# A change to a kernel

A Trainium2 kernel in raw Bass. Each change is traced through the code before it is run; then its result is given, and at the end why.

## The inputs

From the reference program:

~~~python
D_MODEL = 1024
BATCH = 1
SEQ = 256
DEPTH = 1
CTX_LEN = 256
GRID_W = 64
D_MIX = 1024
HEAD_DIM = 64
N_Q_HEADS = 8
N_KV_HEADS = 2
Q_PER_KV = N_Q_HEADS // N_KV_HEADS
D_ATTN = N_Q_HEADS * HEAD_DIM
D_KV = N_KV_HEADS * HEAD_DIM
N_GM_GROUPS = 8
GM_GROUP_DIM = 64
D_GM = N_GM_GROUPS * GM_GROUP_DIM
CHUNK = 128
Q_BLOCK = 128
D_IN = D_ATTN + 2 * D_KV + 2 * D_GM
ROPE_THETA = 10000.0
N_EXPERTS = 16
CAPACITY_FACTOR = 2
EXPERT_FF = 2048
EPS = 1e-6
DEPTH_2 = 2
QBLOCK = 128
WINDOW = 128
MLA_HEADS = D_MODEL // 128
MLA_Q_RANK = D_MODEL // 4
MLA_KV_RANK = D_MODEL // 8
MLA_NOPE = 64
MLA_ROPE = 32
MLA_V = 64
SWA_HEADS = D_MODEL // 128
SWA_KV_HEADS = SWA_HEADS // 4
SWA_HEAD_DIM = 64
FOX_HEADS = D_MODEL // 64
FOX_HEAD_DIM = 64
FOX_WIDTH = FOX_HEADS * FOX_HEAD_DIM
FORGET_BIAS_INIT = 2.0
EVEN_WIDTH = MLA_HEADS * MLA_V + SWA_HEADS * SWA_HEAD_DIM
ODD_SPLITS = (FOX_WIDTH, FOX_WIDTH, FOX_WIDTH, FOX_HEADS, FOX_WIDTH)
N_EVEN = (DEPTH_2 + 1) // 2
def setup_inputs(seed=0):
    out = dict(first_inputs(seed))
    for name, value in second_inputs(seed + 1).items():
        if name != "x":
            out[name + "_2"] = value
    return out
def setup_inputs(seed=0):
    import zlib
    import numpy as np
    out = dict(_drawn_inputs(seed))
    spreads = {}
    factors = {'q_gain': 8.0,
     'k_gain': 8.0,
     'v_gain': 3.978,
     'b_s': 4.162,
     'e_g_in_2': 3.283,
     'e_g_q_a_2': 8.0,
     'e_g_kv_a_2': 5.902,
     'e_sinks_2': 16.164,
     'o_g_in_2': 8.0,
     'o_b_f_2': 8.0}
    for name, (base, spread) in spreads.items():
        noise = np.random.default_rng([zlib.crc32(name.encode()), seed]).standard_normal(out[name].shape)
        drawn = base * np.exp(spread * noise) if base else spread * noise
        out[name] = __import__('jax').numpy.asarray(drawn.astype(out[name].dtype))
    for name, factor in factors.items():
        out[name] = (out[name] * factor).astype(out[name].dtype)
    return out
~~~

## The kernel

This version passes the check below. Parts that the changes do not touch are left out, as marked.

~~~python
from contextlib import ExitStack
import numpy as np
import concourse.bass as bass
from concourse import mybir
F32 = mybir.dt.float32
I32 = mybir.dt.int32
F32R = mybir.dt.float32r
ACT = mybir.ActivationFunctionType
ALU = mybir.AluOpType
AX = mybir.AxisListType
P = 128
D = 1024
T = 256
E = 16
# ... lines 15 to 22 left out
K_ID, K_TRI, K_CM, K_DIST, K_ONE, K_COS, K_SIN, K_IOTA, K_SLOT, K_INV, K_HALF, K_Q, K_END = np.cumsum(
# ... lines 24 to 35 left out
    tok = np.arange(T)
# ... lines 37 to 48 left out
    def wait(self, *tokens):
        for t in tokens:
            if t is None:
                continue
            if isinstance(t, list):
                self.wait(*t)
                continue
            sem, value = t
            if self.seen.get(id(sem), 0) < value:
                self.seen[id(sem)] = value
                self.ops.append(lambda e, s=sem, v=value: e.wait_ge(s, v))
    def do(self, fn, *after, mark=True):
        self.wait(*after)
        if mark:
            self.count += 1
            self.ops.append(lambda e: fn(e).then_inc(self.sem, 1))
            return (self.sem, self.count)
        self.ops.append(fn)
# ... lines 67 to 76 left out
def body(ctx, nc, A, kin, out):
# ... lines 78 to 89 left out
    PS = ctx.enter_context(nc.psum_tensor("PS", [P, 8, 512], F32))
    def sb(name, *shape, dt=F32):
        return ctx.enter_context(nc.sbuf_tensor(name, [P, *shape], dt))
    KC = sb("KC", K_END)
    ident = KC[:, K_ID:K_ID + 128]
# ... lines 95 to 111 left out
    RT = sb("RT", 59)
    bm = sb("bm", 3, 512)
    mrow = bm
# ... lines 115 to 122 left out
    S = sb("S", SC)
    SR = nc.alloc_sbuf_tensor_at("SR", [P, SC], F32R, offset=nc.sbuf_base - 4 * SC)
    def regr(off, *shape):
        return reg(off, *shape, of=SR)
    def reg(off, *shape, of=S):
        n = int(np.prod(shape))
        assert off + n <= SC, (off, n)
        v = of[:, off:off + n]
        if len(shape) > 1:
            names = "abcd"[:len(shape)]
            v = v.rearrange("p (" + " ".join(names) + ") -> p " + " ".join(names),
                            **{k: s for k, s in zip(names, shape)})
        return v
# ... lines 136 to 145 left out
    free = {b: [] for b in range(8)}
    turn = {}
    def bank(group):
        i = turn.get(group, 0)
        while free[group[i % len(group)]] is None and i < turn.get(group, 0) + len(group):
            i += 1
        turn[group] = i + 1
        b = group[i % len(group)]
        assert free[b] is not None, f"bank {b} still held"
        t, free[b] = free[b], None
        return b, t
    ALL6 = (0, 1, 2, 3, 4, 5)
# ... lines 158 to 196 left out
    def weight(key):
        dst, tok = place[key]
        pe.wait(tok)
        return dst
    def split_steps(key, eng):
        dst, tok = place[key]
        hi, lo = second[key]
        k = hi.shape[1]
        step = max(1, k // 4)
        hb = second_before[key][1]
        ready[key] = [None] * k
        def piece(c):
            t1 = act.do(lambda e: e.activation(hi[:, c:c + step, :], dst[:, c:c + step, :], ACT.Copy),
                        tok, t_used[hb] if hb is not None and hb != key else None)
            t2 = eng.do(lambda e: e.tensor_tensor(lo[:, c:c + step, :], dst[:, c:c + step, :],
                                                  hi[:, c:c + step, :].bitcast(F32), ALU.subtract), t1)
            for n in range(c, c + step):
                ready[key][n] = t2
        return [lambda c=c: piece(c) for c in range(0, k, step)]
    def split(key, eng):
        for piece in split_steps(key, eng):
            piece()
    def ahead(key, eng):
        n = order.index(key) + 2
        if n < len(order):
            split(order[n], eng)
            if order[n] == ("qup",):
                split(("kvup",), eng)
    def passes(key, h, kk, wc, hc, swap=False):
# ... lines 226 to 269 left out
    def ring_loads():
        for n, (dst, src, s, before) in enumerate(pending):
            sp.wait(t_used[before] if before is not None else None)
# ... lines 273 to 279 left out
    XC = reg(6144, 2, D)
# ... lines 281 to 304 left out
    def transposes(group, pieces, after, parts=P):
        b, fr = bank(group)
        pe.wait(fr, after)
        for i, in_ in enumerate(pieces):
            tok = pe.do(lambda e, i=i, in_=in_, b=b: e.transpose(PS[0:parts, b, 128 * i:128 * i + 128], in_, ident),
                        mark=i == len(pieces) - 1)
        return b, tok
    ev = [0]
    def evac(dst, src, *after):
        ev[0] += 1
        if ev[0] % 2:
            return dve.do(lambda e: e.tensor_copy(dst, src), *after)
        return act.do(lambda e: e.activation(dst, src, ACT.Copy), *after)
    pe.wait(t_k)
    b, fr = bank(ALL6)
    tok = pe.do(lambda e: e.transpose(PS[:, 0, 0:59], R[0:59, :], ident[0:59, 0:59]), t_r)
    t_rt = dve.do(lambda e: e.tensor_copy(RT[:], PS[:, 0, 0:59]), tok)
    free[b] = [t_rt]
# ... lines 323 to 325 left out
    c_gmix, c_gffn, c_ge, c_go = [RT[:, 8 * i:8 * i + 8] for i in (2, 3, 4, 5)]
    c_bs, c_qa, c_kva = RT[:, 48:56], RT[:, 56:58], RT[:, 58:59]
    t_mcol = {}
    t_mrow = {}
    def modulation_steps(G):
        held = []
        def step(k):
            if k == 0:
                b, fr = bank(ALL6)
# ... lines 335 to 338 left out
            for kk in range(2):
                for j in range(4):
                    tok = pe.do(lambda e, w=w, k=k, kk=kk, j=j, b=b: e.matmul(
                        PS[32 * j:32 * j + 32, b, :], cvec[:, 2 * k + kk, :], w[:, kk, 512 * j:512 * j + 512],
                        start=(k == 0 and kk == 0), stop=(k == 3 and kk == 1)), mark=(kk == 1 and j == 3))
            t_used[("mod", G, k)] = tok
            if k == 3:
                t = dve.do(lambda e: e.tensor_tensor(mrow[:, G, :], PS[:, b, :], bm[:, G, :], ALU.add), tok, t_bm, t_bm0)
                free[b] = [t]
                t_mrow[G] = t
# ... lines 349 to 352 left out
    def modulation_cols(G):
        b, tok = transposes(ALL6, [mrow[:, G, 128 * s:128 * s + 128] for s in range(4)], t_mrow[G])
        t_mcol[G] = dve.do(lambda e: e.tensor_copy(
            mcol[:, G, :, :, :], PS[:, b, :].rearrange("p (s j r) -> p s j r", s=4, r=32)[:, :, :, 0:2]),
                           tok)
        free[b] = [t_mcol[G]]
    def mvec(G, unit0, r):
        return mcol[:, G, :, unit0:unit0 + 2, r].rearrange("p s j -> p j s")
    def ab8(i):
        return ab[:, i, :].rearrange("p (j s) -> p j s", j=2)
    XN = reg(4096, 2, D)
    junk = reg(12288, D)
    junk2 = reg(8192 + 2048, D)
    ss1 = col(4)
    rs1 = col(4)
    tok = t_cv[-1]
    tok2 = None
    for i in (0, 2):
        src, src2 = (X if i < 2 else XC)[:, 0, :], (X if i < 2 else XC)[:, 1, :]
        tok = square_sum(src, ss1[:, i:i + 1], junk, D, t_x if i < 2 else t_c, tok)
        tok2 = dve.do(lambda e, src2=src2, i=i: e.tensor_tensor_reduce(
            junk2, src2, src2, 1.0 / D, 0.0, ALU.mult, ALU.add, ss1[:, i + 1:i + 2]), t_x if i < 2 else t_c, tok2)
    t_rs1 = rstd(rs1, ss1, tok, tok2)
    t_xn = []
    for i in range(4):
        src = X[:, i, :] if i < 2 else XC[:, i - 2, :]
        dst = XN[:, i, :] if i < 2 else XC[:, i - 2, :]
        t_xn.append(dve.do(lambda e, src=src, dst=dst, i=i: e.tensor_scalar(dst, src, rs1[:, i:i + 1], None, ALU.mult),
# ... lines 381 to 385 left out
    HI, LO = regr(4096, 2, 8, 256), regr(0, 2, 8, 256)
    HL = (HI[:, 0], LO[:, 0])
    t_raw = []
    for k in range(8):
# ... lines 390 to 396 stand in the diff
    t_ab = []
    for r in range(2):
        t_ab.append(dve.do(lambda e, r=r: e.scalar_tensor_tensor(
# ... lines 400 to 409 stand in the diff
                t_m[k, r] = dve.do(lambda e, v=v, a_=a_, b_=b_: e.tensor_scalar(v, v, a_, b_, ALU.mult, ALU.add),
                                   t_raw, t_ab)
            else:
                t_m[k, r] = act.do(lambda e, v=v, a_=a_, b_=b_: e.activation(v, v, ACT.Identity, bias=b_, scale=a_),
# ... lines 414 to 423 stand in the diff
        for k in range(k8):
            pe.wait(ready[key][k])
            for n, (l_, r_) in enumerate(passes(key, h, k, slice(o, o + width), slice(128 * tile, 128 * tile + 128))):
                tok = pe.do(lambda e, l_=l_, r_=r_, st=(k == 0 and n == 0), sp_=(k == k8 - 1 and n == 2): e.matmul(
                    PS[:, b, 0:width], l_, r_, start=st, stop=sp_), mark=(k == k8 - 1 and n == 2))
# ... lines 429 to 435 left out
    kv_banks = [bank(ALL6) for i in range(4)]
    pe.wait([fr for _, fr in kv_banks])
    for k in range(8):
        pe.wait(t_hk[k], ready[("in", "kv")][k])
        for i in range(4):
            for n, (l_, r_) in enumerate(passes(("in", "kv"), (HI[:, i // 2], LO[:, i // 2]), k, slice(0, 256),
                                                slice(128 * (i % 2), 128 * (i % 2) + 128))):
                tok = pe.do(lambda e, l_=l_, r_=r_, b=kv_banks[i][0], st=(k == 0 and n == 0), sp_=(k == 7 and n == 2):
                            e.matmul(PS[:, b, 0:256], l_, r_, start=st, stop=sp_), mark=(k == 7 and n == 2))
        if k == 7:
            t_used[("in", "kv")] = tok
    for i in range(4):
        b = kv_banks[i][0]
        t1 = act.do(lambda e, b=b, i=i: e.activation(KV[:, i, :], PS[:, b, 0:256], ACT.Copy), tok)
        t_kvp.append(t1)
        free[b] = [t1]
# ... lines 452 to 457 left out
    for tab, g in ((tabq, qgb), (tabk, kgb)):
        for i, (tr, half) in enumerate(((cosT, 0), (sinT, 1), (sinT, 0), (cosT, 1))):
# ... lines 460 to 462 left out
    t1 = dve.do(lambda e: e.tensor_tensor(sqk, KV[:, :, 0:128], KV[:, :, 0:128], ALU.mult), t_kvev)
    t1 = dve.do(lambda e: e.tensor_reduce(ssk, sqk.rearrange("p t (g d) -> p (t g) d", g=2), AX.X, ALU.add), t1)
    t1 = dve.do(lambda e: e.tensor_scalar(ssk, ssk, 1.0 / 64, None, ALU.mult), t1)
    t1 = rstd(rsk, ssk, t1)
# ... lines 467 to 469 left out
    def rope(dst1, dst2, x1, x2, c1, s2, s1, c2, tmp, *after):
# ... lines 471 to 474 left out
        te = dve.do(lambda e: e.tensor_tensor(dst1, dst1, tmp[0], ALU.subtract), tb)
        return [te, dve.do(lambda e: e.tensor_tensor(dst2, dst2, tmp[1], ALU.add), td)]
    krh = KR.rearrange("p t (g d) -> p t g d", g=2)
    def kt_(i):
        return bc(tabk[:, i, :, :], [P, 2, 2, 32], 2)
    t_kr = rope(krh[:, 0:2, :, 0:32], krh[:, 0:2, :, 32:64], kh[:, 0:2, :, 0:32], kh[:, 0:2, :, 32:64],
# ... lines 481 to 486 stand in the diff
    ssq, rsq = col(16), col(16)
    t_qr = []
    for i in range(2):
        b, tok = project(("in", "q"), HL, i, 512, ALL6)
        qv = QN[:, i, :].rearrange("p (h d) -> p h d", h=8)
        t1 = act.do(lambda e, b=b, i=i: e.activation(sqq[:, i, :], PS[:, b, :], ACT.Square, scale=0.125), tok)
        t1 = dve.do(lambda e, i=i: e.tensor_reduce(ssq[:, 8 * i:8 * i + 8],
                                                   sqq[:, i, :].rearrange("p (h d) -> p h d", h=8), AX.X, ALU.add), t1)
        t1 = rstd(rsq[:, 8 * i:8 * i + 8], ssq[:, 8 * i:8 * i + 8], t1)
        t1 = dve.do(lambda e, b=b, i=i, qv=qv: e.tensor_tensor(
            qv, PS[:, b, :].rearrange("p (h d) -> p h d", h=8), bc(rsq[:, 8 * i:8 * i + 8], [P, 8, 64], 2), ALU.mult), t1)
        free[b] = [t1]
        src = QN[:, i, :].rearrange("p (g n d) -> p g n d", g=2, n=4)
        dst = QR[:, i, :].rearrange("p (n g d) -> p g n d", g=2, n=4)
# ... lines 501 to 503 left out
        t_qr += rope(dst[:, :, :, 0:32], dst[:, :, :, 32:64], src[:, :, :, 0:32], src[:, :, :, 32:64],
# ... lines 505 to 508 left out
    def gelu_part(n, dst, lst, i):
        b, tok = project(("in", n), HL, i, 512, ALL6)
        tok = act.do(lambda e, b=b, i=i, dst=dst: e.activation(dst[:, i, :], PS[:, b, :], ACT.Gelu), tok)
        free[b] = [tok]
        lst.append(tok)
    split(("in", "u"), pool)
    for i in range(2):
        gelu_part("vv", VV, t_vv, i)
    KT = reg(8192, 512)
    b, tok = transposes(ALL6, [KR[:, i, :] for i in range(4)], t_kr)
    t_KT = evac(KT, PS[:, b, :], tok)
    free[b] = [t_KT]
    QT = reg(12288, 2, 512)
    t_QT = []
    for i in range(2):
        b, tok = transposes(ALL6, [QR[:, i, 128 * n:128 * n + 128] for n in range(4)], t_qr)
        t = evac(QT[:, i, :], PS[:, b, :], tok)
        free[b] = [t]
# ... lines 527 to 529 left out
    tok = None
    for i in range(2):
        tok = act.do(lambda e, i=i: e.activation(jv, VV[:, i, :], ACT.Square, scale=512.0 ** -0.5,
                                                 accum_out=ssv[:, i:i + 1]), t_vv, t_kn, tok)
    t1 = rstd(rsv, ssv, tok)
    t_vn = []
    for i in range(2):
        t_vn.append(dve.do(lambda e, i=i: e.scalar_tensor_tensor(
            out=VV[:, i, :], in0=VV[:, i, :], scalar=rsv[:, i:i + 1], in1=vgb, op0=ALU.mult, op1=ALU.mult),
            t1, t_vg))
    def interleaved(a, b_):
        return [h for two in zip(a, b_) for h in two]
    def attention(pairs, pbuf, ptbuf, before, fillers=()):
# ... lines 543 to 606 left out
    MIX = reg(10240, 2, D)
# ... lines 608 to 644 left out
    def turn_ws(hlf):
        b, tok = transposes(ALL6, [WS[:, 4 * hlf + i, :] for i in range(4)], t_ws)
        t = evac(WST[:, 4 * hlf:4 * hlf + 4, :], PS[:, b, :].rearrange("p (g i) -> p g i", g=4), tok)
        free[b] = [t]
        t_wst.append(t)
    t_mixg = []
    def mixed(i):
        b, fr = bank(ALL6)
        pe.wait(fr, t_wst, t_vn)
        for g in range(8):
            tok = pe.do(lambda e, b=b, g=g, i=i: e.matmul(PS[:, b, 64 * g:64 * g + 64], WST[:, g, :],
                                                          VV[:, i, 64 * g:64 * g + 64], start=True, stop=True),
                        mark=g == 7)
        mg = MIX[:, i, 512:1024].rearrange("p (g d) -> p g d", g=8)
        t1 = dve.do(lambda e, b=b, mg=mg: e.tensor_tensor(mg, PS[:, b, :].rearrange("p (g d) -> p g d", g=8),
                                                          bc(c_bs, [P, 8, 64], 2), ALU.add), tok, t_vn, t_QT, t_KT)
        free[b] = [t1]
        t_mixg.append(dve.do(lambda e, i=i: e.tensor_tensor(MIX[:, i, 512:1024], MIX[:, i, 512:1024], U[:, i, :],
                                                            ALU.mult), t1, t_u))
    fillers = [lambda: gelu_part("u", U, t_u, 0), lambda: gelu_part("u", U, t_u, 1),
               lambda: turn_ws(0), lambda: turn_ws(1), lambda: mixed(0), lambda: mixed(1)]
    for G in (1, 2):
        fillers += modulation_steps(G)
    attention(pairs, PB, PT, [t_QT, t_KT, t_kr], fillers)
# ... lines 669 to 680 stand in the diff
        tok = pe.do(lambda e, b=b, j=j: e.matmul(PS[:, b, :], ident[:, 32 * j:32 * j + 1].to_broadcast([P, 128]),
                                                 mrow[:, 1, :], start=True, stop=True), fr, t_mrow[1])
        t_gt1.append(act.do(lambda e, b=b, j=j: e.activation(gtb[:, 512 * j:512 * j + 512], PS[:, b, :], ACT.Copy), tok))
        free[b] = [t_gt1[-1]]
    def back(hi, lo, src, after):
        toks = []
        for m in range(4):
            b, tok = transposes(ALL6, [src[:, i, 128 * (2 * m + kk):128 * (2 * m + kk) + 128]
# ... lines 689 to 691 left out
            t = act.do(lambda e, h_=h_, src_=src_: e.activation(h_, src_, ACT.Copy), tok)
            t = dve.do(lambda e, h_=h_, l_=l_, src_=src_: e.tensor_tensor(l_, src_, h_.bitcast(F32), ALU.subtract), t)
            free[b] = [t]
            toks.append(t)
        return toks
    t_mix = t_mixa + t_mixg
    WRZ = reg(10752, 8, 32)
    MT = (regr(4096, 8, 256), regr(6144, 8, 256))
# ... lines 700 to 714 stand in the diff
        for i in range(2):
            b, tok = project(("out1", h), MT, i, 512, ALL6, after=[t_MT])
            c = slice(512 * h, 512 * h + 512)
            t1 = dve.do(lambda e, b=b, i=i, c=c: e.tensor_tensor(YT[:, i, c], PS[:, b, :], gtb[:, c], ALU.mult),
                        tok, t_gt1)
            free[b] = [t1]
            t_x1.append(dve.do(lambda e, i=i, c=c: e.tensor_tensor(X[:, i, c], X[:, i, c], YT[:, i, c], ALU.add), t1))
    t_mt_used = t_used[("out1", 1)]
    def quarter_squares(src, after, junk_off, jafter):
        ss_ = col(4)
        tok = None
        for h in range(2):
            for i in range(2):
                n = 2 * h + i
                tok = act.do(lambda e, h=h, i=i, n=n: e.activation(
                    reg(junk_off, 512), src[:, i, 512 * h:512 * h + 512], ACT.Square, scale=float(D) ** -0.5,
                    accum_out=ss_[:, n:n + 1]), after[n], jafter, tok)
        return ss_, tok
    def quarter_rstd(outc, ss_, tok):
        t1 = pool.do(lambda e: e.tensor_tensor(outc, ss_[:, 0:2], ss_[:, 2:4], ALU.add), tok)
        return rstd(outc, outc, t1)
    def normalise(dst, src, after, junk_off, jafter, dafter=None):
        ss_, tok = quarter_squares(src, after, junk_off, jafter)
        rs_ = col(2)
# ... lines 739 to 744 stand in the diff
    def turned(dst, src, a_col, b_col, after):
        toks = []
        for m in range(4):
            b, tok = transposes(ALL6, [src[:, i, 128 * (2 * m + kk):128 * (2 * m + kk) + 128]
                                       for kk in range(2) for i in range(2)], after)
            for kk in range(2):
                k = 2 * m + kk
                s_, d_ = PS[:, b, 256 * kk:256 * kk + 256], dst[:, k, :]
                eng = dve if m % 2 else act
                if eng is dve:
                    if b_col is None:
                        t = dve.do(lambda e, s_=s_, d_=d_, k=k: e.tensor_scalar(d_, s_, a_col[:, k:k + 1], None,
                                                                                ALU.mult), tok)
                    else:
                        t = dve.do(lambda e, s_=s_, d_=d_, k=k: e.tensor_scalar(
                            d_, s_, a_col[:, k:k + 1], b_col[:, k:k + 1], ALU.mult, ALU.add), tok)
                else:
                    bias = 0.0 if b_col is None else b_col[:, k:k + 1]
                    t = act.do(lambda e, s_=s_, d_=d_, k=k, bias=bias: e.activation(
                        d_, s_, ACT.Identity, bias=bias, scale=a_col[:, k:k + 1]), tok)
                toks.append(t)
            free[b] = [t]
        return toks
    def turned_split(hi, lo, src, a_col, after):
        toks = []
        for m in range(4):
            b, tok = transposes(ALL6, [src[:, i, 128 * (2 * m + kk):128 * (2 * m + kk) + 128]
# ... lines 772 to 776 left out
            for kk in range(2):
                k = 2 * m + kk
                t = dve.do(lambda e, k=k, kk=kk, b=b: e.scalar_tensor_tensor(
                    out=lo[:, k, :], in0=PS[:, b, 256 * kk:256 * kk + 256], scalar=a_col[:, k:k + 1],
                    in1=hi[:, k, :].bitcast(F32), op0=ALU.mult, op1=ALU.subtract), t1)
                toks.append(t)
            free[b] = [t]
        return toks
# ... lines 785 to 790 stand in the diff
        for m in range(2):
            for q in range(4):
                prods = lr(2 * q + m)
                for n, (l_, r_) in enumerate(prods):
                    tok = pe.do(lambda e, b=b, q=q, l_=l_, r_=r_, st=(m == 0 and n == 0),
                                sp_=(m == 1 and n == len(prods) - 1): e.matmul(
                        PS[32 * q:32 * q + 32, b, 0:r_width], l_, r_, start=st, stop=sp_), mark=(m == 1 and q == 3))
        part = reg(13832 + 0, 256)
        t = dve.do(lambda e, b=b: e.tensor_copy(part, PS[:, b, 0:256]), tok)
        free[b] = [t]
        b2, fr = bank(ALL6)
        pe.wait(fr, t)
        for i in range(2):
            tok = pe.do(lambda e, i=i: e.matmul(PS[:, b2, 16 * i:16 * i + 16], part[:, 128 * i:128 * i + 128], quarters,
                                                start=True, stop=True), mark=i == 1)
        return b2, tok
    b, tok = by_quarters(lambda k: [(WRZ[:, k, :], H2T[:, k, :])], 256, [t_h2, t_wrz])
# ... lines 808 to 810 left out
    t1 = dve.do(lambda e: e.tensor_reduce(mxr, lg, AX.X, ALU.max), tok)
    t1 = dve.do(lambda e: e.tensor_scalar(mxr, mxr, -1.0, None, ALU.mult), t1)
    for i in range(2):
        t1 = act.do(lambda e, i=i, b=b: e.activation(aff[:, i, :], PS[:, b, 16 * i:16 * i + 16], ACT.Exp,
                                                bias=mxr[:, i:i + 1], accum_out=smr[:, i:i + 1]), t1)
    free[b] = [t1]
    t1 = dve.do(lambda e: e.reciprocal(rir, smr), t1)
    t_aff = dve.do(lambda e: e.tensor_tensor(aff, aff, bc(rir, [P, 2, 16], 2), ALU.mult), t1)
    b, fr = bank(ALL6)
    pe.wait(fr, t_aff)
    for i in range(2):
        tok = pe.do(lambda e, i=i, b=b: e.transpose(PS[0:16, b, 128 * i:128 * i + 128], aff[:, i, :], ident), mark=i == 1)
# ... lines 823 to 828 left out
    t1 = dve.do(lambda e, b=b: e.tensor_copy(affT, PS[0:16, b, 0:256]), tok, t_mixa, t_mixg)
    free[b] = [t1]
    cur = affT
    for r in range(4):
        t1 = dve.do(lambda e, cur=cur: e.max(m8, cur), t1)
        t1 = dve.do(lambda e, cur=cur, r=r: e.match_replace(wk[r % 2], m8, cur, -1.0), t1)
        cur = wk[r % 2]
    sel = wk[0]
    t1 = dve.do(lambda e: e.tensor_scalar(sel, wk[1], -1.0, None, ALU.is_equal), t1)
    t_pgg = dve.do(lambda e: e.tensor_tensor(pg[:, 1, :], affT, sel, ALU.mult), t1)
    t1 = dve.do(lambda e: e.tensor_tensor_scan(cum, sel, sel, 0.0, ALU.add, ALU.bypass), t1)
    t1 = dve.do(lambda e: e.tensor_tensor(pg[:, 0, :], cum, sel, ALU.mult), t1)
    t_pg = dve.do(lambda e: e.tensor_scalar(pg[:, 0, :], pg[:, 0, :], -1.0, None, ALU.add), t1)
    b, fr = bank(ALL6)
    pe.wait(fr, t_pg)
# ... lines 844 to 850 stand in the diff
    t_sel = []
    for i in range(2):
        t_sel.append(dve.do(lambda e, i=i: e.tensor_tensor(
            SEL[:, i, :, :], bc(post[:, i, :], [P, E, 32], 2), bc(iota, [P, E, 32], 1), ALU.is_equal), t1))
    XE = reg(0, 8, 512)
    def gather(q, group):
# ... lines 857 to 870 stand in the diff
                if kh:
                    t = dve.do(lambda e, s_=s_, d_=d_, k=k: e.tensor_scalar(d_, s_, ab[:, 4, k:k + 1], ab[:, 5, k:k + 1],
                                                                            ALU.mult, ALU.add), tok)
                else:
# ... lines 875 to 877 left out
            toks.append(t)
        return toks
    t_xe = gather(0, ALL6)
    t_xes = {0: t_xe}
    BIA = reg(14336, 8, 256)
    def tables(t_xe):
# ... lines 884 to 897 left out
        t1 = dve.do(lambda e: e.tensor_copy(pflt, prow.bitcast(I32)), t_pos)
        bp, fr = bank(B4)
        tok = pe.do(lambda e: e.transpose(PS[:, bp, 0:2], pflt, ident[0:2, 0:2]), fr, t1)
        t1 = dve.do(lambda e: e.tensor_copy(posf, PS[:, bp, 0:2]), tok)
        free[bp] = [t1]
# ... lines 903 to 907 left out
        for n, (quarter, shift) in enumerate(((0.25, float(np.pi / 2)), (0.0, 0.0))):
            r_ = rcs[:, n, :, :]
            t1 = dve.do(lambda e, quarter=quarter: e.tensor_scalar(nrd, ang, float(1 / (2 * np.pi)), quarter,
                                                                   ALU.mult, ALU.add), t_ang, t_rcs)
            t1 = dve.do(lambda e: e.tensor_scalar(nrd, nrd, MAG, None, ALU.add), t1)
            t1 = dve.do(lambda e: e.tensor_scalar(nrd, nrd, MAG, None, ALU.subtract), t1)
            t1 = dve.do(lambda e, r_=r_: e.scalar_tensor_tensor(out=r_, in0=nrd, scalar=-C1, in1=ang,
                                                                op0=ALU.mult, op1=ALU.add), t1)
            for cc in (C2, C3):
                t1 = dve.do(lambda e, r_=r_, cc=cc: e.scalar_tensor_tensor(out=r_, in0=nrd, scalar=-cc, in1=r_,
                                                                           op0=ALU.mult, op1=ALU.add), t1)
            if shift:
                t1 = dve.do(lambda e, r_=r_, shift=shift: e.tensor_scalar(r_, r_, shift, None, ALU.add), t1)
# ... lines 921 to 925 left out
    YE = [reg(6144 + 512 * i, 512) for i in range(2)]
    EQ = [reg(7168 + 256 * i, 256) for i in range(2)]
    GT = [reg(7680 + 256 * i, 256) for i in range(2)]
    t_hb, t_ht, t_ye, t_gt = [t_xe] * 2, [t_xe] * 2, [t_xe] * 2, [t_xe] * 2
    t_eq = [t_xe] * 2
# ... lines 931 to 937 stand in the diff
        if e_ == 0:
            pe.wait(acc_free)
        for i in range(2):
# ... lines 941 to 947 stand in the diff
        for k in range(4):
            w = weight((name, e_, k))
            for kk in range(2):
                for j in range(4):
                    tok = pe.do(lambda e, w=w, k=k, kk=kk, j=j: e.matmul(
                        PS[32 * j:32 * j + 32, b, :], XE[:, 2 * k + kk, 32 * e_:32 * e_ + 32],
                        w[:, kk, 512 * j:512 * j + 512],
                        start=(k == 0 and kk == 0), stop=(k == 3 and kk == 1)), mark=(kk == 1 and j == 3))
            t_used[(name, e_, k)] = tok
        return tok
    pe.wait(t_xe)
    for e_ in range(E):
        m = e_ % 2
        b, fr = bank(B4)
        tok = pe.do(lambda e, b=b, e_=e_: e.matmul(PS[:, b, :], ident[0:16, e_:e_ + 1].to_broadcast([16, 128]),
                                                   pg.rearrange("p a t -> p (a t)"), start=True, stop=True),
                    fr, t_pg, t_pgg)
        t1 = dve.do(lambda e, b=b, m=m: e.tensor_scalar(EQ[m], PS[:, b, 0:256], slotc, None, ALU.is_equal), tok, t_eq[m])
        t1 = dve.do(lambda e, b=b, m=m: e.tensor_tensor(GT[m], PS[:, b, 256:512], EQ[m], ALU.mult), t1, t_gt[m])
        t_eq[m] = gt_tok[e_] = t1
        free[b] = [t1]
        if e_ == 0:
            for q in range(1, 4):
                t_xes[q] = gather(q, B4)
        if e_ == 1:
            t_bia, t_rcs = tables(t_xes[3])
        pe.wait(t_xes[e_ // 4])
        b1, fr = bank(B4)
        pe.wait(fr)
        tok = up("w1", e_, b1)
        t_s = act.do(lambda e, b1=b1, m=m: e.activation(HB[m], PS[:, b1, :], ACT.Silu), tok, t_hb[m])
        free[b1] = [t_s]
        b3, fr = bank(B4)
        pe.wait(fr)
        if e_:
            scatter(e_ - 1)
        tok = up("w3", e_, b3)
        t_h = dve.do(lambda e, b3=b3, m=m: e.tensor_tensor(HB[m], PS[:, b3, :], HB[m], ALU.mult), tok, t_s)
        free[b3] = [t_h]
        b, tok = transposes(B4, [HB[m][:, 128 * s:128 * s + 128] for s in range(4)], t_h)
        t_hb[m] = tok
        t_t = act.do(lambda e, b=b, m=m: e.activation(HT[m], PS[:, b, :], ACT.Copy), tok, t_ht[m])
        free[b] = [t_t]
        b, fr = bank(B4)
        pe.wait(fr, t_t)
        for j in range(4):
            w = weight(("w2", e_, j))
            for s in range(4):
                for dh in range(2):
                    q = 64 * dh + 32 * (s % 2)
                    tok = pe.do(lambda e, b=b, w=w, j=j, s=s, dh=dh, q=q, m=m: e.matmul(
                        PS[q:q + 32, b, :], HT[m][:, 128 * s + 32 * j:128 * s + 32 * j + 32],
                        w[:, s, 512 * dh:512 * dh + 512], start=(j == 0 and s < 2), stop=(j == 3 and s >= 2)),
                        mark=(s == 3 and dh == 1))
            t_used[("w2", e_, j)] = tok
        t_ht[m] = tok
        ye_tok[e_] = dve.do(lambda e, b=b, m=m: e.tensor_tensor(YE[m], PS[:, b, :], G2, ALU.mult), tok, t_ye[m], t_g2)
        free[b] = [ye_tok[e_]]
    t_acc = scatter(E - 1)
    split(("e", "a"), pool)
    XN3 = reg(2048, 2, D)
# ... lines 1009 to 1020 stand in the diff
                         t1, tok)
            t2 = dve.do(lambda e, i=i, c=c: e.tensor_tensor(XN3[:, i, c], X[:, i, c], gfb[:, c], ALU.mult), t1, t_gf)
            t_y.append(t2)
            tok = act.do(lambda e, i=i, c=c, n=n: e.activation(reg(0, 512), XN3[:, i, c], ACT.Square,
                                                               scale=float(D) ** -0.5, accum_out=ssy[:, n:n + 1]),
                         t2, tok)
    t2 = pool.do(lambda e: e.tensor_tensor(rs_, ssx[:, 0:2], ssx[:, 2:4], ALU.add), tok)
    t2 = pool.do(lambda e: e.tensor_scalar(rs_, rs_, EPS, None, ALU.add), t2)
    t1 = pool.do(lambda e: e.tensor_scalar(ra_, rs_, EPS, None, ALU.mult), t2)
    t1 = pool.do(lambda e: e.tensor_tensor(ra_, ra_, ssy[:, 0:2], ALU.add), t1)
    t1 = pool.do(lambda e: e.tensor_tensor(ra_, ra_, ssy[:, 2:4], ALU.add), t1)
    t2 = pool.do(lambda e: e.tensor_tensor(ra_, ra_, KC[:, K_HALF:K_HALF + 2], ALU.pow), t1)
    t1 = pool.do(lambda e: e.tensor_tensor(rs_, rs_, KC[:, K_HALF:K_HALF + 2], ALU.pow), t2)
    XF = reg(6144, 2, D)
    t_n = [dve.do(lambda e: e.tensor_scalar(XF[:, 0, :], XN3[:, 0, :], ra_[:, 0:1], None, ALU.mult), t2, t_y),
           act.do(lambda e: e.activation(XF[:, 1, :], XN3[:, 1, :], ACT.Copy, scale=ra_[:, 1:2]), t2, t_y)]
# ... lines 1037 to 1040 left out
    HE = (regr(4096, 8, 256), extra(0, 8))
    t_HE = turned_split(*HE, XF, c_ge, t_n + [t_acc])
    split(("e", "qs"), dve)
# ... lines 1044 to 1048 left out
    for i in range(2):
        b, tok = project(("e", "a"), HE, i, 416, ALL6, after=[t_HE])
        tz = dve.do(lambda e, b=b, i=i: e.tensor_copy(ZA[:, i, :], PS[:, b, 0:416]), tok, t_n)
        free[b] = [tz]
# ... lines 1053 to 1056 left out
    t1 = rstd(rsa, ssa, tj)
    ahead(("e", "a"), pool)
    for i in range(2):
        t_za.append(dve.do(lambda e, i=i: e.tensor_scalar(ZA[:, i, 0:256], ZA[:, i, 0:256], rsa[:, 2 * i:2 * i + 1],
                                                          None, ALU.mult), t1))
        t_za.append(dve.do(lambda e, i=i: e.tensor_scalar(ZA[:, i, 256:384], ZA[:, i, 256:384],
                                                          rsa[:, 2 * i + 1:2 * i + 2], None, ALU.mult), t1))
# ... lines 1064 to 1066 left out
    def straight_bank(key, h, n2):
        b, fr = bank(ALL6)
        pe.wait(fr)
        for nn in range(2):
            n = 2 * n2 + nn
            for k in range(8):
                pe.wait(ready[key][k])
                for m, (l_, r_) in enumerate(passes(key, h, k, slice(128 * n, 128 * n + 128), slice(0, 256), swap=True)):
                    tok = pe.do(lambda e, l_=l_, r_=r_, nn=nn, st=(k == 0 and m == 0), sp_=(k == 7 and m == 2): e.matmul(
                        PS[:, b, 256 * nn:256 * nn + 256], l_, r_, start=st, stop=sp_),
                                mark=(nn == 1 and k == 7 and m == 2))
        t_used[key] = tok
        return b, tok
    for n2 in range(2):
        b, tok = straight_bank(("e", "qs"), HE, n2)
        t = evac(QST[:, 2 * n2:2 * n2 + 2, :], PS[:, b, :].rearrange("p (n t) -> p n t", n=2), tok, t_acc)
        free[b] = [t]
        t_qst.append(t)
    ahead(("e", "qs"), pool)
    b, fr = bank(ALL6)
# ... lines 1087 to 1097 left out
    free[b] = [t_kst]
# ... lines 1099 to 1101 left out
        b, tok = project(("e", "kvs"), HE, i, 128, ALL6, o=128)
        t_vs.append(act.do(lambda e, b=b, i=i: e.activation(VS[:, i, :], PS[:, b, 0:128], ACT.Copy), tok, t_rcs))
        free[b] = [t_vs[-1]]
    CT = (regr(1024 + 256, 3, 256), extra(2048, 3))
    t_ct = []
    for kk in range(3):
        b, tok = transposes(ALL6, [ZA[:, i, 128 * kk:128 * kk + 128] for i in range(2)], t_za)
        g_ = c_qa[:, kk:kk + 1] if kk < 2 else c_kva
        t1 = act.do(lambda e, b=b, kk=kk, g_=g_: e.activation(CT[0][:, kk, :], PS[:, b, 0:256],
                                                              ACT.Identity, bias=0.0, scale=g_), tok, t_n)
        t_ct.append(dve.do(lambda e, b=b, kk=kk, g_=g_: e.scalar_tensor_tensor(
            out=CT[1][:, kk, :], in0=PS[:, b, 0:256], scalar=g_, in1=CT[0][:, kk, :].bitcast(F32),
            op0=ALU.mult, op1=ALU.subtract), t1, t_acc))
        free[b] = [t_ct[-1]]
# ... lines 1116 to 1150 left out
        t_km.append(dve.do(lambda e, i=i: e.tensor_copy(KM[:, i, :, 64:96], bc(KP[:, i, :], [P, 8, 32], 1)),
                           t_kp, t_acc))
# ... lines 1153 to 1195 left out
    for src, dst, lst, aft in ((QK, QMT, t_qmt, t_qk), (KM, KMT, t_kmt, t_km)):
# ... lines 1197 to 1202 left out
    def masked(hs, nk, cols, bias, scale, mx, nm, sm, lower=None, shift=None, first=None):
# ... lines 1204 to 1241 left out
    def outputs(dst, i, half, ob, gate, lst, after=None):
# ... lines 1243 to 1255 left out
    OT = (regr(6144, 8, 256), extra(2048, 8))
# ... lines 1257 to 1305 left out
    def residual(name, src_t, after):
        toks = []
        for h in range(2):
            for i in range(2):
                b, tok = project((name, h), src_t, i, 512, ALL6, after=[after])
                c = slice(512 * h, 512 * h + 512)
                t1 = dve.do(lambda e, b=b, i=i, c=c: e.tensor_tensor(X[:, i, c], PS[:, b, :], X[:, i, c], ALU.add), tok)
                free[b] = [t1]
                toks.append(t1)
            if h == 0:
                ahead((name, 0), dve)
        return toks
    t_x3 = residual("out2", OT, t_OT)
    t_ot_used = t_used[("out2", 1)]
    NC_ = regr(14592, 256)
    WFZ = reg(14848, 8, 32)
    KQR = regr(15488, 16)
# ... lines 1323 to 1325 left out
    t_kq = act.do(lambda e: e.activation(KQR, quarters, ACT.Copy), t_zero)
    XN4 = reg(8192, 2, D)
    t_n = normalise(XN4, X, t_x3, 12800, [t_o2])
    HO = (regr(0, 8, 256), extra(0, 8))
    t_HO = turned_split(*HO, XN4, c_go, t_n + [t_x3])
    fl = col(32).rearrange("p (t h) -> p t h", t=2)
    F1 = reg(14336, 2, 16)
    F2 = reg(14368, 2, 16)
# ... lines 1334 to 1339 stand in the diff
    free[b] = [t1]
    t1 = dve.do(lambda e: e.tensor_scalar(F2, F1, -1.0, None, ALU.mult), t1)
    t1 = dve.do(lambda e: e.tensor_tensor(F2, F1, F2, ALU.min), t1)
    t1 = act.do(lambda e: e.activation(F2, F2, ACT.Exp), t1)
    t_u1 = dve.do(lambda e: e.tensor_scalar(F3, F2, 1.0, None, ALU.add), t1)
    t_ln = act.do(lambda e: e.activation(F4, F3, ACT.Ln), t_u1)
    t1 = dve.do(lambda e: e.tensor_scalar(F3, F3, -1.0, None, ALU.add), t_ln)
    t1 = dve.do(lambda e: e.tensor_scalar(F5, F3, 0.0, None, ALU.is_equal), t1)
    t1 = dve.do(lambda e: e.tensor_tensor(F3, F3, F5, ALU.add), t1)
    t1 = dve.do(lambda e: e.tensor_tensor(F4, F4, F5, ALU.add), t1)
    t1 = dve.do(lambda e: e.reciprocal(F3, F3), t1)
    t1 = dve.do(lambda e: e.tensor_tensor(F4, F4, F3, ALU.mult), t1)
# ... lines 1352 to 1371 stand in the diff
    pe.do(lambda e, b=b: e.matmul(PS[:, b, 16:32], tri, F1[:, 1, :], start=True, stop=False), mark=False)
    tok = pe.do(lambda e, b=b: e.matmul(PS[:, b, 16:32], ones, F1[:, 0, :], start=False, stop=True))
    t_cs = dve.do(lambda e, b=b: e.tensor_copy(fl, PS[:, b, 0:32].rearrange("p (t h) -> p t h", t=2)), tok)
    free[b] = [t_cs]
    b, fr = bank(ALL6)
    pe.wait(fr, t_cs)
    for i in range(2):
        tok = pe.do(lambda e, i=i, b=b: e.transpose(PS[0:16, b, 128 * i:128 * i + 128], fl[:, i, :], ident), mark=i == 1)
    for r in (0, 64):
        t1 = dve.do(lambda e, b=b, r=r: e.tensor_scalar(NC_[r:r + 16], PS[0:16, b, 0:256], -8.0, None, ALU.mult),
                    tok, t_zero)
        t_nc = dve.do(lambda e, b=b, r=r: e.scalar_tensor_tensor(
# ... lines 1384 to 1391 stand in the diff
        for i in range(2):
            b, tok = project(("o", f"v{h}"), HO, i, 512, ALL6)
            t_vf.append(evac(VF[:, i, 512 * h:512 * h + 512], PS[:, b, :], tok, t_x3, t_OT))
            free[b] = [t_vf[-1]]
        ahead(("o", f"v{h}"), dve)
    OT3 = (regr(10752, 8, 256), extra(2048, 8))
# ... lines 1398 to 1406 left out
    for half, i in ((0, 0), (0, 1), (1, 1), (1, 0)):
# ... lines 1408 to 1411 left out
        for h0 in range(8 * half, 8 * half + 8, 2 * per):
            two = []
            for odd in range(2):
# ... lines 1415 to 1417 left out
                for h in hs:
                    def score(b, c, i=i, h=h, nk=nk, r=64 * (h % 2)):
                        pe.wait(t_qf, t_kf, t_nc, t_kq)
                        pe.do(lambda e: e.matmul(PS[:, b, c:c + nk], QF[r:r + 64, h // 2, 128 * i:128 * i + 128],
                                                 KF[r:r + 64, h // 2, 0:nk], start=True, stop=False), mark=False)
                        return pe.do(lambda e: e.matmul(PS[:, b, c:c + nk], KQR[r:r + 48, h:h + 1].to_broadcast([48, 128]),
# ... lines 1424 to 1426 left out
                soft, scale_ = masked(hs, nk, cols, lambda h, nk=nk: cmask[:, 256 - nk:256], 0.125, mx4, nm4, sm4,
                              shift=fl[:, i, hs[0]:hs[-1] + 1:2], first=[t_x3, t_HO, t_bia])
# ... lines 1429 to 1431 left out
                if hs[-1] % 8 == 7:
                    ld["done"] = outputs(OT3, i, half, ob, t_sg2, t_o3, [t_x3])
                two.append(ld)
            pairs.append(two)
    attention(pairs, [reg(8192 + 512 * n, 512) for n in range(4)], [reg(12800, 512), reg(13312, 512)],
              [t_HO], gates)
    g2b = reg(4096, D)
# ... lines 1439 to 1441 left out
    ssf, tok = quarter_squares(X, t_x4, 8192, [t_o3])
    rsf = col(2)
    t1 = quarter_rstd(rsf, ssf, tok)
# ... lines 1445 to 1488 left out
~~~

## The check

Each version is built for the chip and then run in the instruction-level simulator with its race detector on. The run must end, and the outputs must be finite and agree with the reference within bounds. A version can fail by a data race, a semaphore race, a deadlock, NaN or inf, wrong values, a read of memory that it has not written, or a refusal by the build. The simulator fills memory that was never written with NaN and refuses most reads of bytes that still belong to an earlier tile.

## Change 1, to the kernel above

~~~diff
--- before.py
+++ after.py
@@ -390,7 +390,7 @@
         b, tok = transposes(ALL6, [(XN if i < 2 else XC)[:, i % 2, 128 * k:128 * k + 128] for i in range(4)], t_xn)
         t_raw.append(evac(RAW[:, :, k, :], PS[:, b, :].rearrange("p (r t) -> p r t", r=2), tok))
         free[b] = [t_raw[-1]]
-    split(("in", "kv"), pool)
+    kv_pieces = split_steps(("in", "kv"), pool)
     steps0[2]()
     steps0[3]()
     modulation_cols(0)
@@ -400,10 +400,11 @@
             out=ab8(2 * r), in0=mvec(0, 2, r), scalar=1.0, in1=c_gmix.rearrange("p (j s) -> p j s", j=2),
             op0=ALU.add, op1=ALU.mult), t_mcol[0]))
         t_ab.append(dve.do(lambda e, r=r: e.tensor_copy(ab8(2 * r + 1), mvec(0, 0, r))))
-    split(("in", "q"), pool)
     t_hk = [[] for _ in range(8)]
     t_m = {}
     for k in range(9):
+        if k % 2 == 0 and k < 8:
+            kv_pieces[k // 2]()
         for r in range(2 if k < 8 else 0):
             v, a_, b_ = RAW[:, r, k, :], ab[:, 2 * r, k:k + 1], ab[:, 2 * r + 1, k:k + 1]
             if r == 0:
@@ -414,10 +415,13 @@
                                    t_raw, t_ab)
         for r in range(2 if k else 0):
             v, hi_, lo_ = RAW[:, r, k - 1, :], HI[:, r, k - 1, :], LO[:, r, k - 1, :]
-            t1 = act.do(lambda e, v=v, hi_=hi_: e.activation(hi_, v, ACT.Copy), t_m[k - 1, r], t_raw)
+            if r == 0:
+                t1 = dve.do(lambda e, v=v, hi_=hi_: e.tensor_copy(hi_, v), t_m[k - 1, r], t_raw)
+            else:
+                t1 = act.do(lambda e, v=v, hi_=hi_: e.activation(hi_, v, ACT.Copy), t_m[k - 1, r], t_raw)
             t_hk[k - 1].append(dve.do(lambda e, v=v, hi_=hi_, lo_=lo_: e.tensor_tensor(lo_, v, hi_.bitcast(F32),
                                                                                        ALU.subtract), t1))
-    split(("in", "vv"), dve)
+    split(("in", "q"), dve)
     def project(key, h, tile, width, group, k8=8, o=0, after=()):
         b, fr = bank(group)
         pe.wait(fr, *after)
@@ -481,6 +485,7 @@
                 kt_(0), kt_(1), kt_(2), kt_(3), (rt[:, 0], rt[:, 1]), t_kn, t_tab)
     t_kr.append(dve.do(lambda e: e.tensor_tensor(krh[:, 2:4, :, :], kh[:, 2:4, :, :],
                                                  bc(kgb[:], [P, 2, 2, 64], 1, 1), ALU.mult), t_kn))
+    split(("in", "vv"), dve)
     QN = reg(6144, 2, 512)
     QR = reg(7168, 2, 512)
     sqq = reg(12288, 2, 512)
@@ -669,12 +674,6 @@
     split(("out1", 0), pool)
     split(("out1", 1), dve)
     t_gf = load(pool, gfb, A["g_final"].partition_broadcast(P), t_vn)
-    modulation_cols(1)
-    modulation_cols(2)
-    t_ab2 = [dve.do(lambda e: e.scalar_tensor_tensor(
-        out=ab8(4), in0=mvec(2, 0, 0), scalar=1.0, in1=c_gffn.rearrange("p (j s) -> p j s", j=2),
-        op0=ALU.add, op1=ALU.mult), t_mcol[2]),
-        dve.do(lambda e: e.tensor_copy(ab8(5), mvec(1, 2, 0)), t_mcol[1])]
     t_gt1 = []
     for j in range(2):
         b, fr = bank(ALL6)
@@ -700,15 +699,6 @@
     t_MT = back(*MT, MIX, t_mix)
     t_wrz = pool.do(lambda e: e.memset(WRZ, 0.0), t_MT)
     t_wrz = pool.do(lambda e: e.tensor_copy(WRZ[:, :, 0:16], wr[:]), t_wrz, t_wr)
-    G2 = reg(10240, 512)
-    b, fr = bank(ALL6)
-    pe.wait(fr, t_mrow[2])
-    for j in range(2):
-        tok = pe.do(lambda e, b=b, j=j: e.matmul(
-            PS[64 * j:64 * j + 64, b, :], ident[:, 64 + 32 * j:65 + 32 * j].to_broadcast([P, 64]), mrow[:, 2, :],
-            start=True, stop=True))
-    t_g2 = act.do(lambda e, b=b: e.activation(G2, PS[:, b, :], ACT.Copy), tok, t_MT)
-    free[b] = [t_g2]
     YT = reg(2048, 2, D)
     t_x1 = []
     for h in range(2):
@@ -739,6 +729,21 @@
         t1 = quarter_rstd(rs_, ss_, tok)
         return [dve.do(lambda e: e.tensor_scalar(dst[:, 0, :], src[:, 0, :], rs_[:, 0:1], None, ALU.mult), t1, dafter),
                 act.do(lambda e: e.activation(dst[:, 1, :], src[:, 1, :], ACT.Copy, scale=rs_[:, 1:2]), t1, dafter)]
+    modulation_cols(1)
+    modulation_cols(2)
+    t_ab2 = [dve.do(lambda e: e.scalar_tensor_tensor(
+        out=ab8(4), in0=mvec(2, 0, 0), scalar=1.0, in1=c_gffn.rearrange("p (j s) -> p j s", j=2),
+        op0=ALU.add, op1=ALU.mult), t_mcol[2]),
+        dve.do(lambda e: e.tensor_copy(ab8(5), mvec(1, 2, 0)), t_mcol[1])]
+    G2 = reg(10240, 512)
+    b, fr = bank(ALL6)
+    pe.wait(fr, t_mrow[2])
+    for j in range(2):
+        tok = pe.do(lambda e, b=b, j=j: e.matmul(
+            PS[64 * j:64 * j + 64, b, :], ident[:, 64 + 32 * j:65 + 32 * j].to_broadcast([P, 64]), mrow[:, 2, :],
+            start=True, stop=True))
+    t_g2 = act.do(lambda e, b=b: e.activation(G2, PS[:, b, :], ACT.Copy), tok, t_MT)
+    free[b] = [t_g2]
     XN2 = reg(8192, 2, D)
     t_xn2 = normalise(XN2, X, t_x1, 13312, [t_mix])
     H2T = reg(4096, 8, 256)
@@ -785,6 +790,12 @@
     act.wait(t_ab2)
     dve.wait(t_ab2)
     t_h2 = turned(H2T, XN2, ab[:, 4, :], ab[:, 5, :], t_xn2 + [t_mt_used])
+    XH, XL = regr(14336, 2, D), regr(8192, 2, D)
+    t_xs = []
+    for i in range(2):
+        t1 = act.do(lambda e, i=i: e.activation(XH[:, i, :], XN2[:, i, :], ACT.Copy), t_h2)
+        t_xs.append(pool.do(lambda e, i=i: e.tensor_tensor(XL[:, i, :], XN2[:, i, :], XH[:, i, :].bitcast(F32),
+                                                           ALU.subtract), t1))
     def by_quarters(lr, r_width, after):
         b, fr = bank(ALL6)
         pe.wait(fr, after)
@@ -844,7 +855,7 @@
     for i in range(2):
         tok = pe.do(lambda e, i=i, b=b: e.transpose(PS[:, b, 16 * i:16 * i + 16], pg[:, 0, 128 * i:128 * i + 128],
                                                     ident[0:16, 0:16]), mark=i == 1)
-    SEL = reg(11264, 2, E, 32)
+    SEL = regr(11264, 2, E, 32)
     post = col(32).rearrange("p (t e) -> p t e", t=2)
     t1 = dve.do(lambda e, b=b: e.tensor_copy(post, PS[:, b, 0:32].rearrange("p (t e) -> p t e", t=2)), tok)
     free[b] = [t1]
@@ -857,14 +868,14 @@
         toks = []
         for kh in range(2):
             b, fr = bank(group)
-            pe.wait(fr, t_sel)
+            pe.wait(fr, t_sel, t_xs)
             for kk in range(4):
-                for i in range(2):
+                for i, x_ in ((0, XH), (0, XL), (1, XH), (1, XL)):
                     k = 4 * kh + kk
-                    tok = pe.do(lambda e, b=b, i=i, k=k, kk=kk: e.matmul(
-                        PS[:, b, 128 * kk:128 * kk + 128], XN2[:, i, 128 * k:128 * k + 128],
+                    tok = pe.do(lambda e, b=b, i=i, k=k, kk=kk, x_=x_: e.matmul(
+                        PS[:, b, 128 * kk:128 * kk + 128], x_[:, i, 128 * k:128 * k + 128],
                         SEL[:, i, 4 * q:4 * q + 4, :].rearrange("p e s -> p (e s)"),
-                        start=(i == 0), stop=(i == 1)), mark=(kk == 3 and i == 1))
+                        start=(i == 0 and x_ is XH), stop=(i == 1 and x_ is XL)), mark=(kk == 3 and i == 1 and x_ is XL))
             for kk in range(4):
                 k = 4 * kh + kk
                 s_, d_ = PS[:, b, 128 * kk:128 * kk + 128], XE[:, k, 128 * q:128 * q + 128]
@@ -931,7 +942,7 @@
     acc_free = [free[b] for b in (4, 5, 6, 7)]
     for b in (4, 5, 6, 7):
         free[b] = None
-    gt_tok, ye_tok = {}, {}
+    gt_tok, ye_tok, t_bank = {}, {}, {}
     def scatter(e_):
         m = e_ % 2
         pe.wait(gt_tok[e_], ye_tok[e_])
@@ -941,7 +952,10 @@
             for dh in range(2):
                 tok = pe.do(lambda e, i=i, dh=dh, m=m: e.matmul(
                     PS[:, 4 + 2 * i + dh, :], GT[m][64 * dh:64 * dh + 64, 128 * i:128 * i + 128],
-                    YE[m][64 * dh:64 * dh + 64, :], start=(e_ == 0), stop=(e_ == E - 1)), mark=(i == 1 and dh == 1))
+                    YE[m][64 * dh:64 * dh + 64, :], start=(e_ == 0), stop=(e_ == E - 1)),
+                            mark=(e_ == E - 1 or (i == 1 and dh == 1)))
+                if e_ == E - 1:
+                    t_bank[i, dh] = tok
         t_ye[m] = t_gt[m] = tok
         return tok
     def up(name, e_, b):
@@ -1009,12 +1023,12 @@
     ssx, ssy = col(4), col(4)
     rs_, ra_ = col(2), col(2)
     tok, t_y = None, []
-    for dh in range(2):
-        for i in range(2):
+    for i in range(2):
+        for dh in range(2):
             n = 2 * dh + i
             c = slice(512 * dh, 512 * dh + 512)
             t1 = dve.do(lambda e, i=i, dh=dh, c=c: e.tensor_tensor(X[:, i, c], PS[:, 4 + 2 * i + dh, :], X[:, i, c],
-                                                                   ALU.add), t_acc)
+                                                                   ALU.add), t_bank[i, dh])
             free[4 + 2 * i + dh] = [t1]
             tok = act.do(lambda e, i=i, c=c, n=n: e.activation(reg(0, 512), X[:, i, c], ACT.Square,
                                                                scale=float(D) ** -0.5, accum_out=ssx[:, n:n + 1]),
@@ -1334,6 +1348,21 @@
     F3 = reg(14400, 2, 16)
     F4 = reg(14432, 2, 16)
     F5 = reg(14464, 2, 16)
+    def straight(names, dst, after):
+        toks = []
+        for hf, nm in enumerate(names):
+            for n2 in range(2):
+                b, tok = straight_bank(("o", nm), HO, n2)
+                t = evac(dst[:, 4 * hf + 2 * n2:4 * hf + 2 * n2 + 2, :],
+                         PS[:, b, :].rearrange("p (n t) -> p n t", n=2), tok, after)
+                free[b] = [t]
+                toks.append(t)
+            ahead(("o", nm), dve)
+        return toks
+    ahead(("out2", 1), dve)
+    QF = reg(2048, 8, 256)
+    pe.wait(t_HO)
+    t_qf = straight(("q0",), QF[:, 0:4, :], t_x3)
     b, tok = by_quarters(lambda k: [(WFZ[:, k, :], h_[:, k, :].bitcast(F32)) for h_ in HO], 256, [t_HO, t_wfz])
     t1 = dve.do(lambda e, b=b: e.tensor_tensor(F1, PS[:, b, 0:32].rearrange("p (t h) -> p t h", t=2),
                                           bc(bfb[:], [P, 2, 16], 1), ALU.add), tok, t_bf, t_x3, t_bia)
@@ -1352,20 +1381,9 @@
     t1 = dve.do(lambda e: e.tensor_tensor(F4, F4, F2, ALU.mult), t1)
     t1 = dve.do(lambda e: e.tensor_scalar(F1, F1, 0.0, None, ALU.min), t1)
     t_lf = dve.do(lambda e: e.tensor_tensor(F1, F1, F4, ALU.subtract), t1)
-    def straight(names, dst, after):
-        toks = []
-        for hf, nm in enumerate(names):
-            for n2 in range(2):
-                b, tok = straight_bank(("o", nm), HO, n2)
-                t = evac(dst[:, 4 * hf + 2 * n2:4 * hf + 2 * n2 + 2, :],
-                         PS[:, b, :].rearrange("p (n t) -> p n t", n=2), tok, after)
-                free[b] = [t]
-                toks.append(t)
-            ahead(("o", nm), dve)
-        return toks
-    ahead(("out2", 1), dve)
-    QF = reg(2048, 8, 256)
-    t_qf = straight(("q0", "q1"), QF, t_x3)
+    t_qf += straight(("q1",), QF[:, 4:8, :], t_x3)
+    KF = reg(4096, 8, 256)
+    t_kf = straight(("k0",), KF[:, 0:4, :], t_x3)
     b, fr = bank(ALL6)
     pe.wait(fr, t_lf)
     pe.do(lambda e, b=b: e.matmul(PS[:, b, 0:16], tri, F1[:, 0, :], start=True, stop=True), mark=False)
@@ -1384,8 +1402,7 @@
             out=NC_[r + 32:r + 48], in0=PS[0:16, b, 0:256], scalar=-8.0, in1=NC_[0:16].bitcast(F32),
             op0=ALU.mult, op1=ALU.subtract), t1)
     free[b] = [t_nc]
-    KF = reg(4096, 8, 256)
-    t_kf = straight(("k0", "k1"), KF, t_x3)
+    t_kf += straight(("k1",), KF[:, 4:8, :], t_x3)
     VF = reg(6144, 2, D)
     t_vf = []
     for h in range(2):
~~~

### Trace

1. The hunks in order.
- Kv split becomes four pieces issued inside the k loop.
- The q split leaves pool and goes to dve after the loop. HI for r=0 is now written by dve.
- The vv split moves below the `t_kr` append.
- `modulation_cols(1)`, `modulation_cols(2)`, `t_ab2` and G2 move below the out1 projection.
- New `XH` (14336, 2048 words) and `XL` (8192, 2048 words), both F32R, with tokens `t_xs`.
- SEL becomes F32R, and gather issues four matmuls per kk.
- The last scatter marks each matmul into `t_bank`. The X update loops i outside dh.
- `straight` is defined earlier. The order becomes q0, forget gate, q1, k0, cumulative sum, k1.

2. Kv pieces. k=8 gives `step = max(1, k // 4)` = 2, so there are pieces at c=0,2,4,6. The guard `k % 2 == 0 and k < 8` calls indices 0,1,2,3 at k=0,2,4,6; k=8 calls none. `ready[key] = [None] * k` runs at list creation, and every entry is filled before `pe.wait(t_hk[k], ready[("in", "kv")][k])`. No None is left to drop a wait.

3. Could the later q and vv splits make a cycle? Act and the second engine wait for the weight's load and `t_used[hb]`. In the old order both splits were issued before the kv projection, and any `hb` entry they need already existed. Their ACT halves stood in front of kv's KV evacuations. The new order asks for those tokens later, after more work is queued. q is split before `project(("in", "q"), ...)` and vv before `gelu_part("vv", ...)`, so `ready` is set in both cases.

4. HI on dve. `HI` is 4096..8191 over XN and XC. The dve copy waits for `t_m[k - 1, r], t_raw`, and `t_raw` follows every transpose of XN and XC. LO waits for t1, a token of dve itself, so the same-engine read-after-write carries a semaphore. PE waits for `t_hk`, which holds the LO token, and that follows HI. Operands are SBUF fp32 in and F32R out. The rounding of a DVE copy into F32R is not stated by the Trainium skill. DVE already writes F32R through the LO subtract, which converts its fp32 result on the same write side, and LO is computed from the HI actually stored.

5. Moved modulation. `mrow` for G=1 and 2 is written by fillers inside attention; the transposes wait for `t_mrow[G]`. The consumers are `act.wait(t_ab2)` and `dve.wait(t_ab2)`, still after the new place. The gtb matmul reads mrow[1] directly and carries `t_mrow[1]`, so it never needed the column form. G2 at 10240..10751 lies over MIX; its write waits for `t_MT`, after MIX was transposed. WRZ begins at 10752, so they touch without overlap. YE still names `t_g2`.

6. XL shares exactly the bytes of XN2. Is there a reader of XN2 left? The transposes in `turned` are covered by `t_h2`, every evacuation token. XH for each i is made from XN2[i] after `t_h2`, and pool's in-place subtract waits for that t1. The two i halves are disjoint. Gather no longer reads XN2. The subtract is elementwise at identical addresses with pool in SBUF only, so no PSUM operand reaches GPSIMD.

7. XH ends at 14336+2048=16384, the same end as `BIA = reg(14336, 8, 256)`, so the assertion in `reg` holds. Neighbours: the normalise junk is 13312..13823; `part` is 13832..14087. Neither reaches 14336. Older contents from the mixer end with `t_mix`, which `t_xn2` follows. The placement of affT, wk, cum and pg is left out, as is the BIA write. The call is `tables(t_xes[3])` at e_=1. That token list comes from evacuations of the last gather, after all reads of XH. Whether BIA uses it cannot be read here. gfb must survive BIA to be read by XN3, so it is not in this range.

8. Gather. PE waits for `fr, t_sel, t_xs`. For each kk the order is (0,XH),(0,XL),(1,XH),(1,XL): start only on the first, stop only on the last. Four kk groups share a bank, but each finishes before the next clears bits, so cleared bits hurt no open sum; cleared data is kept, as the Trainium skill's PSUM page says. The mark falls on kk=3, i=1, XL. Both operands are F32R: SEL through `regr` and X through `regr`. SEL is 0 or 1, so the high plus low sum restores nearly fp32. Any reader of SEL in omitted lines cannot be seen; the printed one is gather.

9. Scatter. For e_=15 all four matmuls are marked, so `t_bank[i, dh]` gets counts c+1..c+4 in order. For e_<15 only the last is marked. The X update of bank 4+2i+dh waits for its own matmul; PE may still write another bank, which is not a collision. Junk at 0..511 and XN3 at 2048..4095 lie over XE. XE's last reads are `up("w3", 15, b3)`, issued ahead of scatter(15), and TensorE matmuls complete in program order by the skill's TensorE page, so `t_bank[0, 0]` covers them.

10. YE and GT (6144..8191) are overwritten by XF, which waits for `t2, t_y`. `t_y` holds all four updates and so all four banks. `n = 2 * dh + i` is unchanged, hence `ssx[:, 0:2]` plus `ssx[:, 2:4]` still pairs the halves of each i. Banks 4..7 are all released inside the loop.

11. Odd layer. q0 fills QF[:,0:4], q1 QF[:,4:8]; k0 and k1 likewise for KF. `hf` is 0 in each call, giving offsets 0 and 2. QF is 2048..4095, beside HO's 0..2047. KF is 4096..6143, clear of XN4 (8192..), `part`, F1..F5 and NC_. Each evacuation carries `t_x3`. PE waits for `t_HO` before q0. `ahead(("out2", 1), dve)` still precedes q0's `ahead`, so the splits keep their order. Each `ahead` follows the matching `t_used`. The score waits use the extended `t_qf` and `t_kf`.

12. Does the gate chain on dve deadlock behind a split? Split waits concern PE work already queued, for instance `t_used` of q0 or k0. PE's wait for `t_lf` comes after k0's matmuls, so those can finish. By-quarters returns its own b, and `straight` keeps its b local, so `free[b] = [t1]` releases the right bank.

13. No fault follows from the printed lines. The riskiest new access is XH in 14336..16383, closed on the entry side by the `t_h2` wait and on the exit side by the `t_xes[3]` argument, with some placements unseen. The forecast is a pass, with residual doubt in that hidden layout.

Verdict before the run: it passes the check (chance of passing: 80 in 100).

### Result

The version passed the check.

## Why change 1 passed

A near version failed with a data race:

~~~text
RaceCondition: Single-core race (core 0)
WRITE(SR_56) without proper synchronization with prior op READ(SR_56) which is PE instruction #3256, but this WRITE is only synchronized with PE instructions through #3242.
Prior Instruction I-4279 :  PE Matmult out=[dt.float32@PS_set:[[4096, 128], [1, 256]]] in=[dt.float32r@SR_56_set:[[16384, 128], [1, 256]], dt.float32r@RR4_53_set:[[4096, 128], [1, 128]]] start_tensor_calc=False stop_tensor_calc=False tile_size=(128, 128) tile_position=(0, 0) 
[cut]
~~~

From that version to this one:

~~~diff
--- before.py
+++ after.py
@@ -1362,4 +1362,5 @@
     ahead(("out2", 1), dve)
     QF = reg(2048, 8, 256)
+    pe.wait(t_HO)
     t_qf = straight(("q0",), QF[:, 0:4, :], t_x3)
     b, tok = by_quarters(lambda k: [(WFZ[:, k, :], h_[:, k, :].bitcast(F32)) for h_ in HO], 256, [t_HO, t_wfz])
~~~

The easiest place to break is the q0 projection, which now runs ahead of the forget gate. Neither printed wait in `straight_bank` covers its activations: `pe.wait(fr)` guards the bank and `pe.wait(ready[key][k])` guards the split weight. Before the change PE met `[t_HO, t_wfz]` in `by_quarters` first, and in-order waiting on PE's queue covered the later q0. With q0 moved ahead, that cover comes too late. The line `pe.wait(t_HO)` restores it, since `t_HO` holds the tokens of `turned_split(*HO, XN4, c_go, ...)`.

The near version differs only by lacking that line. Its message names a PE read of `SR_56`, 256 float32r columns with a 128-column `RR4_53` operand. That fits `straight_bank` with `swap=True`. The conflicting write to `SR_56` was ordered with PE only through #3242, while the read is #3256. The write is likely `turned_split` filling HO's high half at `regr(0, 8, 256)`; the message does not print the writing instruction. The message reports the pair as a write not ordered after an earlier PE read, which is how it looks when PE reads ahead of the write that it should have waited for. The moved consumer lost it and the added line returns it.

On a chip. No chip run of this version is shown, and a pass in the simulator leaves that open.

The trace in hindsight. The forecast was right. Step 11 decided it: "PE waits for `t_HO` before q0" names the protecting line, though it does not say that `straight_bank` has no wait on HO or that `by_quarters` used to supply it. Step 13 ranked XH as riskiest; the near run points to HO instead. Step 3 leaves its cycle question open, and step 12 relies on "PE work already queued" while the split order stands in left-out lines; the pass shows no deadlock in the simulator. Step 7 leaves scratch placements and BIA's write unseen, and its claim about gfb is an inference; the pass shows no race or overwrite there. Step 4's doubt on F32R rounding is settled only as far as the simulator goes.

To carry over. When a consumer on an in-order queue is moved ahead of a neighbour, list the waits that neighbour carried and check that the moved block has its own for every operand, as with `t_HO` here.
